# A change to a kernel

A Trainium2 kernel in raw Bass. Each change is traced through the code before it is run; then its result is given, and at the end why.

## The inputs

From the reference program:

~~~python
D_MODEL = 2048
BATCH = 1
SEQ = 256
DEPTH = 1
N_MIXERS = 2
N_HEADS = 16
HEAD_DIM = 128
N_KV_GROUPS = 4
HEADS_PER_GROUP = N_HEADS // N_KV_GROUPS
CMP_BLOCK = 32
CMP_STRIDE = 16
CMP_HIDDEN = 2 * HEAD_DIM
SEL_BLOCK = 64
SEL_TOPK = 16
WINDOW = 512
Q_BLOCK = 128
N_GATES = 3
KV_WIDTH = N_KV_GROUPS * HEAD_DIM
NSA_IN_COLS = N_HEADS * HEAD_DIM + 6 * KV_WIDTH + N_GATES * N_HEADS
REL_BUCKETS = 32
REL_MAX_DIST = 128
SSM_GROUP = 16
SSM_GROUPS = D_MODEL // SSM_GROUP
SSM_STATE = 64
D_FF = ((8 * D_MODEL + 2) // 3 + 255) // 256 * 256
N_NSA_LAYERS = (DEPTH + N_MIXERS - 1) // N_MIXERS
N_S5_LAYERS = DEPTH // N_MIXERS
RMS_EPS = 1e-6
NEG_INF = -1e30
FORCE_SCORE = 1e9
CHUNK = 64
MLSTM_HEADS = 8
MLSTM_WIDTH = D_MODEL
MLSTM_HEAD_DIM = MLSTM_WIDTH // MLSTM_HEADS
QK_CONV_WIDTH = 4
POOL_GROUPS = 4
POOL_WIDTH = D_MODEL // 2
POOL_GROUP_DIM = POOL_WIDTH // POOL_GROUPS
POOL_WINDOWS = (2, 4, 8, 16)
_drawn_inputs = setup_inputs
def setup_inputs(seed=0):
    out = dict(first_inputs(seed))
    for name, value in second_inputs(seed + 1).items():
        if name != "x":
            out[name + "_2"] = value
    return out
def setup_inputs(seed=0):
    import zlib
    import numpy as np
    out = dict(_drawn_inputs(seed))
    spreads = {}
    factors = {'mix_norm_g': 3.259,
     'cmp_pos_k': 7.917,
     'mlstm_i_bias_2': 64.0,
     'qk_conv_b_2': 8.0,
     'mlstm_norm_w_2': 3.088,
     'ffn_norm_g': 4.253,
     'cmp_pos_v': 2.715}
    for name, (base, spread) in spreads.items():
        noise = np.random.default_rng([zlib.crc32(name.encode()), seed]).standard_normal(out[name].shape)
        drawn = base * np.exp(spread * noise) if base else spread * noise
        out[name] = jnp.asarray(drawn.astype(out[name].dtype))
    for name, factor in factors.items():
        out[name] = (out[name] * factor).astype(out[name].dtype)
    return out
~~~

## The kernel

This version passes the check below. Parts that the changes do not touch are left out, as marked.

~~~python
import math
from contextlib import ExitStack, contextmanager
import numpy as np
import concourse.bass as bass
from concourse import mybir
F32 = mybir.dt.float32
F32R = mybir.dt.float32r
ACT = mybir.ActivationFunctionType
ALU = mybir.AluOpType
P = 128
S = 256
D = 2048
TT = S // P
KT = D // P
HEADS, GROUPS, DH = 16, 4, 128
HPG = HEADS // GROUPS
CB, CS = 32, 16
NC = (S - CB) // CS + 1
# ... lines 19 to 21 left out
CH = 2 * DH
MH, MD = 8, 256
# ... lines 24 to 27 left out
BLK, FT = 512, 4
HB, HT = BLK // 2, FT // 2
CC = 1024
NB = KT // 2
ND = FKT // 2
RING = 4
AHEAD = 3
NUP = FF // BLK
# ... lines 36 to 44 stand in the diff
C_ML = C_DOWN + 4 * ND
# ... lines 46 to 59 stand in the diff
O_SEL, O_CMP, O_WIN = 0, TRI, TRI + 32
PCOLS = O_WIN + TRI
Q_CONV, K_CONV, N_W, P_SC, P_W = 0, 20, 40, 44, 46
P_BAND = P_W + TT * PG
CUR = P_BAND + TT * S
MIX, FFN, FINAL, PRE, POST = range(5)
# ... lines 66 to 70 left out
class Pos:
    def __init__(self, base, i=0, n=0):
        if isinstance(i, int):
            base, i, n = base + i * n, 0, 0
        assert n % RING == 0
        self.base, self.i, self.n = base, i, n
    def at(self, j):
        return self.base + j if self.n == 0 else self.i * self.n + (self.base + j)
    def slot(self, j):
        return (self.base + j) % RING
    def lap(self, j):
        lap = (self.base + j) // RING
        return lap if self.n == 0 else self.i * (self.n // RING) + lap
    def exists(self, j):
        return self.n != 0 or self.base + j < CHUNKS
    def after_first_lap(self, j):
        return self.n != 0 or self.base + j >= RING
# ... lines 88 to 90 left out
    def link(self, instruction):
        self.k += 1
        instruction.then_inc(self.done, 1)
        base = self.start + self.k
        self.engine.wait_ge(self.done, base if isinstance(self.i, int) else self.i * self.per + base)
# ... lines 96 to 104 left out
def program(nc, d):
    ctx = ExitStack()
    def sb(name, shape, dt=F32, scope=ctx):
        return scope.enter_context(nc.sbuf_tensor(name, shape, dt))
    def sem(name):
        return ctx.enter_context(nc.semaphore(name))
    raw = [sb(f"raw{n}", [P, CC]) for n in range(RING)]
    w_hl = [sb(f"w_hl{n}", [P, 2, CC], F32R) for n in range(RING)]
    x_hl = sb("x_hl", [P, KT, 2, S], F32R)
# ... lines 114 to 120 left out
    cross = sb("cross", [P, HT, S])
    rms = sb("rms", [P, 5, S + TT])
    rtmp = sb("rtmp", [P, S + TT])
    with ExitStack() as s1:
        k_all = sb("k_all", [P, GROUPS, KC + 2 * S], scope=s1)
        v_sw = sb("v_sw", [P, 2, TT, GROUPS * DH], scope=s1)
        bias = sb("bias", [P, HEADS, S + TT * NC], scope=s1)
        gate = sb("gate", [P, HEADS, 3, TT], scope=s1)
        g_sig = sb("g_sig", [3 * HEADS, S], scope=s1)
        q_t = sb("q_t", [P, HPG, S], scope=s1)
# ... lines 131 to 137 left out
        hid_in = sb("hid_in", [GROUPS * NC, 2, CH], scope=s1)
        hid = sb("hid", [P, 2, 2, GROUPS * NC], scope=s1)
        with ExitStack() as s1a:
            ohd = sb("ohd", [BUCKETS + 1, 2 * S], scope=s1a)
            u_row = sb("u_row", [HEADS, 2 * S], scope=s1a)
# ... lines 143 to 150 stand in the diff
            prob_t = sb("prob_t", [P, 2, TRI], scope=s1c)
            prob_ct = sb("prob_ct", [NC, S], scope=s1c)
            bias_g = sb("bias_g", [P, HPG, S + TT * NC], scope=s1c)
            top = sb("top", [P, 3, TT], scope=s1c)
            ntop = sb("ntop", [P, 3, TT], scope=s1c)
# ... lines 156 to 165 stand in the diff
            cur = sb("cur", [P, CUR], scope=s3a)
            decay = sb("decay", [P, MH, TRI], scope=s3a)
            emm = sb("emm", [P, TT, MH], scope=s3a)
# ... lines 169 to 178 left out
            g_fm = rtmp[0:2 * MH, 0:S]
# ... lines 180 to 197 left out
    sets = [ctx.enter_context(nc.psum_tensor(f"set{n}", [P, 2 * BLK], F32)) for n in range(2)]
    m_01 = ctx.enter_context(nc.psum_tensor("misc01", [P, 2 * BLK], F32))
# ... lines 200 to 202 left out
    hi_ready, lo_ready = sem("hi_ready"), sem("lo_ready")
    chunks_done = sem("chunks_done")
    taken = sem("taken")
    crossed = sem("crossed")
# ... lines 207 to 215 left out
    blk_in_ready, blk_h_ready, blk_ready = sem("blk_in_ready"), sem("blk_h_ready"), sem("blk_ready")
    hid_ready, hid_done, hid_copied, kvc_sum, kvc_ready = sem("hid_ready"), sem("hid_done"), sem("hid_copied"), sem("kvc_sum"), sem("kvc_ready")
# ... lines 218 to 241 left out
    def sums(unit):
        both = sets[unit % 2][:, :].rearrange("p (f m s) -> p f m s", f=HT, m=2)
# ... lines 244 to 246 left out
    def rows(n, count=FT):
        return row(n).unsqueeze(1).to_broadcast([P, count, S])
    def col(n, t):
# ... lines 250 to 255 stand in the diff
            return Pos(C_ML), B_ML
        unit = B_ML + 1 + 2 * b
        return Pos(C_ML + 1 + b * NB, i, NML), (unit + 12 * i if isinstance(i, int) else i * 12 + unit)
    def ml_set(i, b):
        return (B_ML + (0 if isinstance(i, int) and i == 0 and b == 0 else 1)) % 2
    @block.sync
    def _(sp):
        def load(c, slot):
            sp.dma_start(raw[slot][:, :], d["weights"][c]).then_inc(raw_ready[slot], 16)
# ... lines 265 to 269 left out
        with sp.Fori(1, CHUNKS // RING) as i:
            for n in range(RING):
                sp.wait_ge(lo_ready, i * RING + (n - RING + 1))
                load(i * RING + n, n)
        for c in range(CHUNKS // RING * RING, CHUNKS):
            sp.wait_ge(lo_ready, c - RING + 1)
            load(c, c % RING)
        for n, ready, count in ((0, y_ready, 1), (1, y_ready, 2), (2, y2_ready, 1), (3, y_ready, 3)):
            sp.wait_ge(ready, count)
# ... lines 279 to 281 left out
    def _(pool):
        own = Chain(pool, pool_own)
# ... lines 284 to 294 left out
        pool.dma_start(bias[:, :, 0:S], bass.AP(tensor=u_dram.tensor, offset=0,
                                              ap=[[1, P], [2 * S, HEADS], [1, S]])).then_inc(bias_in, 16)
# ... lines 297 to 303 left out
        def group(gi, first=False, last_group=False):
            for n in range(HPG):
# ... lines 306 to 315 left out
                pr, sh = prob[n % 2], share[n % 2]
                for b, t, lo, w in ((1, 0, O_SEL, P), (1, 1, O_SEL + P, S), (0, 0, O_CMP, NC),
                                    (0, 1, O_CMP + 16, NC), (2, 0, O_WIN, P), (2, 1, O_WIN + P, S)):
# ... lines 319 to 325 stand in the diff
        with pool.Fori(1, GROUPS - 1) as gi:
            group(gi)
        group(GROUPS - 1, last_group=True)
        pool.wait_ge(chunks_done, C_ML)
# ... lines 330 to 332 left out
        pool.wait_ge(decay_ready, MH // 2)
# ... lines 334 to 340 left out
        part = y_t[:, 2 * FT:3 * FT, :]
        own.link(g.tensor_tensor(part, part, rows(POST), ALU.mult))
        g.tensor_tensor(part, part, h[:, 2 * FT:3 * FT, :], ALU.add).then_inc(y2_ready, 1)
    @block.scalar
    def _(act):
        own = Chain(act, act_own)
        a = nc.scalar.activation
        def split(at, j):
            if not at.exists(j):
                return
# ... lines 351 to 357 stand in the diff
                act.wait_ge(taken, unit)
            a(dst, src, ACT.Copy).then_inc(crossed, 1)
        def splits(at, count, extras=None, unit=None, the_set=0):
            for j in range(count):
                split(at, j + AHEAD)
                if unit is not None and j == count // 2:
                    take_cross(at.at(j), unit, sums(the_set)[1], cross[:, :, :])
                if extras and j in extras:
                    extras[j]()
            if unit is not None:
                take_cross(at.at(count), unit + 1, sums(the_set + 1)[1], cross[:, :, :])
        def operand(kt, n):
            gain = gain2[:, kt] if n is None else gains[:, n, kt]
            a(x_hl[:, kt, 0, :], h[:, kt, :], ACT.Copy, scale=gain).then_inc(xh_ready, 1)
# ... lines 372 to 380 left out
        for n in range(4):
# ... lines 382 to 386 left out
            for kt in range(4 * n, 4 * n + 4):
                operand(bass.ds(kt, 1), MIX)
        def square_x(n):
            square(x_sq[n], h[:, 4 * n:4 * n + 4, :], None).then_inc(sq_ready, 1)
        splits(Pos(C_KV), NB, {n: lambda n=n: square_x(n) for n in range(4)} | {7: lambda: root(MIX, 1)}, B_KV)
        splits(Pos(C_KV + NB), NB, None, B_KV + 2)
# ... lines 393 to 415 stand in the diff
            for b, t, lo, w in ((1, 0, O_SEL, P), (1, 1, O_SEL + P, S), (0, 0, O_CMP, NC),
                                (0, 1, O_CMP + 16, NC), (2, 0, O_WIN, P), (2, 1, O_WIN + P, S)):
                last = a(pr[:, lo:lo + w], pr[:, lo:lo + w], ACT.Exp, bias=ntop[:, b, t:t + 1],
                         accum_out=total[n % 2][:, b, t:t + 1])
            last.then_inc(exps_done, 1)
        def take_pt(gi, n):
# ... lines 422 to 427 left out
            a(prob_ct[:, P:S], m[3][0:NC, TRI:BLK], ACT.Copy).then_inc(pt_ready, 1)
        def attention(gi, slot):
            n = slot // 2
            if slot % 2 == 0:
                if real(gi, n - 2):
                    take_pt(gi, n - 2)
                if real(gi, n - 1):
# ... lines 435 to 441 stand in the diff
        def out_operand(n):
            for f in range(FT):
# ... lines 444 to 451 left out
        def up(i, first):
# ... lines 453 to 457 left out
            a(f_hl[:, bass.ds(i * FT, FT), 0, :], f_b[:, :, :], ACT.Copy).then_inc(fh_ready, 1)
# ... lines 459 to 473 left out
        def zg_sigmoid(i):
            act.wait_ge(taken, i * 12 + (B_ML + 13))
            a(t2[:, :, :], t1[:, :, :], ACT.Sigmoid).then_inc(zg_sig, 1)
        def ya_high(i):
            act.wait_ge(ya_made, i + 1)
            a(ya_hl[:, bass.ds(i * FT, FT), 0, :], hn, ACT.Copy).then_inc(yah_ready, 1)
        def mlstm(i, first):
# ... lines 481 to 483 left out
                root(PRE, 4)
            act.wait_ge(taken, ml_block(i, 0)[1] + 2)
# ... lines 486 to 492 stand in the diff
                a(g_t[:, 1, :, :], g_t[:, 1, :, :], ACT.Ln, bias=1.0).then_inc(g2_log, 1)
            def yb_high():
                act.wait_ge(yb_made, i + 1)
                a(yb_hl[:, bass.ds(i * 2, 2), 0, :], t2[:, 2:4, :], ACT.Copy).then_inc(ybh_ready, 1)
# ... lines 497 to 499 left out
            def decays(pair):
                act.wait_ge(decay_arg, 1)
                for k in (2 * pair, 2 * pair + 1):
                    for t in range(TT):
                        part = decay[:, k, t * P:(t + 1) * P + t * P]
# ... lines 505 to 513 left out
            def take_pmt(n):
                act.wait_ge(mpt_done, i * 2 + (n + 1))
                a(pm_t[:, :], m[1][:, 0:TRI], ACT.Copy).then_inc(mpt_ready, 1)
# ... lines 517 to 530 left out
        def merge(i, extras=None):
# ... lines 532 to 540 left out
            a(m_hl[:, bass.ds(i * FT, FT), 0, :], m_t[:, :, :], ACT.Copy).then_inc(mh2_ready, 1)
# ... lines 542 to 562 left out
    def _(dve):
        own = Chain(dve, dve_own)
        v = nc.vector
        tt, stt = v.tensor_tensor, v.scalar_tensor_tensor
        def split(at, j):
# ... lines 568 to 575 stand in the diff
                    urgent[j]()
                split(at, j + AHEAD)
                if half and j == count // 2:
                    dve.wait_ge(chunks_done, at.at(count // 2))
                    half()
                if extras and j in extras:
                    extras[j]()
            dve.wait_ge(chunks_done, at.at(count))
        def psum(number):
            return sets[number % 2][:, :].rearrange("p (f s) -> p f s", f=FT)
        def summed(dst, unit, the_set, no_cross):
            dve.wait_ge(crossed, unit + (1 - no_cross))
            return tt(dst, sums(the_set)[0], cross[:, :, :], ALU.add)
        def halves(dst):
            return [dst[:, h * HT:(h + 1) * HT, :] for h in range(2)]
        def operand(kt, n, count):
            gain = gain2[:, kt] if n is None else gains[:, n, kt]
            dve.wait_ge(xh_ready, count)
            stt(x_hl[:, kt, 1, :], h[:, kt, :], gain, x_hl[:, kt, 0, :].bitcast(F32),
                ALU.mult, ALU.subtract).then_inc(x_ready, 1)
        def variance(count, bank=0, width=S + TT):
            dve.wait_ge(stats_sum, count)
            own.link(v.tensor_scalar(rtmp[:, 0:width], m[bank][:, 0:width], 1.0 / D, EPS, ALU.mult, ALU.add))
            v.reciprocal(rtmp[:, 0:width], rtmp[:, 0:width]).then_inc(var_ready, 1)
# ... lines 600 to 621 left out
        def take(unit, the_set, no_cross, dst, norm, scale=None):
# ... lines 623 to 627 left out
        def take_block(at, unit, the_set, no_cross, dst, norm, scale=None, free=None, **steps):
            low, high = halves(dst)
            def take_low():
                if free:
                    dve.wait_ge(*free)
                take(unit, the_set, no_cross, low, norm, scale)
            splits(at, NB, half=take_low, **steps)
            take(unit + 1, the_set + 1, no_cross, high, norm, scale)
        def take_tokens(number, dsts, norm, width=BLK):
            for t in range(TT):
                last = v.tensor_scalar(dsts[t], sets[number % 2][:, t * width:t * width + dsts[t].shape[-1]],
                                       col(norm, t), None, ALU.mult)
            last.then_inc(taken, 1)
        def relative():
            dve.wait_ge(rel_done, 1)
            v.tensor_copy(u_row[:, :], m[3][0:HEADS, :]).then_inc(u_ready, 1)
        def first_half():
            dve.wait_ge(u_out, 16)
            summed(kv_c[:, 0, 0:HT, :], B_KV, B_KV, 0).then_inc(taken, 1)
# ... lines 647 to 649 left out
        splits(Pos(C_KV), NB, {1: relative, 2: lambda: add_x_squares(0, 1, 2), 4: lambda: add_x_squares(2, 3, 4),
                               5: all_x_squares, 7: lambda: variance(1)}, half=first_half)
        own.link(summed(kv_c[:, 0, HT:, :], B_KV + 1, B_KV + 1, 0))
        dve.wait_ge(rms_ready, 1)
# ... lines 654 to 659 stand in the diff
                if n == 0:
                    dve.wait_ge(small_in, 80)
                for half in range(2):
                    src = kv_c[:, n, :, :].rearrange("p g (c l) -> p l g c", l=CS)[:, :, :, half:half + NC]
                    tt(blk_in[:, half * CS:(half + 1) * CS, :, :], src,
                       pos[:, n, half * CS:(half + 1) * CS].unsqueeze(2).unsqueeze(3)
# ... lines 666 to 675 stand in the diff
                dst = k_all[:, half * HT:(half + 1) * HT, KC:].rearrange("p g (t n s) -> p g n t s", t=TT, n=2)[:, :, n, :, :]
                dve.wait_ge(crossed, unit + 1)
                own.link(tt(dst, sums(unit)[0].rearrange(split_in_two, t=TT),
                            cross[:, :, :].rearrange(split_in_two, t=TT), ALU.add))
# ... lines 680 to 691 stand in the diff
            for t in range(TT):
                last = v.tensor_copy(gate[:, :, :, t],
                                     m[0][:, t * 48:(t + 1) * 48].rearrange("p (b h) -> p h b", b=3))
            own.link(last)
# ... lines 696 to 705 stand in the diff
                          m[2][:, 0:4 * GROUPS * NC]).then_inc(hid_copied, 1)
        def compressed():
            dve.wait_ge(kvc_sum, 1)
            v.tensor_copy(k_all[:, :, 0:NC], m[0][:, 0:GROUPS * NC].rearrange("p (g c) -> p g c", g=GROUPS))
            v.tensor_copy(v_c[:, :, :].rearrange("p g d -> p (g d)"), m[1][0:NC, :]).then_inc(kvc_ready, 1)
        def mask_scores(gi, n):
# ... lines 712 to 723 left out
            whole = m_01[:, :].rearrange("p (t s) -> p t s", t=TT)
# ... lines 725 to 747 left out
        def take_head(gi, n):
            head = gi * HPG + n
            dve.wait_ge(o_done, head + 1)
            halves = "p (t s) -> p t s"
            src = m[1][:, 0:S].rearrange(halves, t=TT)[:, :, ::-1]
            high = o_hl[:, bass.ds(head, 1), 0, :].rearrange("p a (t s) -> p (a t) s", t=TT)
            low = o_hl[:, bass.ds(head, 1), 1, :].rearrange("p a (t s) -> p (a t) s", t=TT)
            own.link(v.tensor_copy(high, src))
            tt(low, src, high.bitcast(F32), ALU.subtract).then_inc(o_ready, 1)
        def heads_out(gi, slots=NB):
# ... lines 758 to 760 left out
                make_share(gi, n - 1)
            if real(gi, n):
                mask_scores(gi, n)
# ... lines 764 to 774 stand in the diff
            tt(h[:, kts, :], sums(number)[1], h[:, kts, :], ALU.add).then_inc(taken, 1)
        def out_operands(n, count):
            dve.wait_ge(taken, count)
            for f in range(FT):
                operand(bass.ds(n * FT + f, 1), FFN, n * FT + (KT + f + 1))
        def out_block(n):
            kts = bass.ds(n * FT, FT)
            tt(h[:, kts, :], psum(B_OUT + n), h[:, kts, :], ALU.add).then_inc(taken, 1)
            out_operands(n, B_OUT + n + 1)
        def first_out():
            dve.wait_ge(chunks_done, C_OUT + 14)
# ... lines 786 to 791 left out
        for n in (2, 3):
            unit = B_OUT + 2 * n - 2
            splits(Pos(C_OUT, n, NB), NB, {1: h_squares(n - 1)},
                   half=lambda n=n, unit=unit: add_to_h(unit, bass.ds(n * FT, HT)))
            add_to_h(unit + 1, bass.ds(n * FT + HT, HT))
            out_operands(n, unit + 2)
        def up(i, first):
            if first:
                splits(Pos(C_UP), NB, {1: h_squares(3), 4: lambda: variance(2)}, half=lambda: summed(
                    f_a[:, 0:HT, :], B_UP, B_UP, NO_CROSS_UP).then_inc(taken, 1))
# ... lines 802 to 814 left out
            kts = bass.ds(i * FT, FT)
            tt(f_hl[:, kts, 1, :], f_b[:, :, :], f_hl[:, kts, 0, :].bitcast(F32), ALU.subtract).then_inc(f_ready, 1)
# ... lines 817 to 821 left out
        for j in range(4):
            unit = B_DOWN + 2 * j
            splits(Pos(C_DOWN + j * ND), ND, final_squares(j - 1) if j else None,
                   half=lambda unit=unit, j=j: add_to_h(unit, bass.ds(j * FT, HT)))
            add_to_h(unit + 1, bass.ds(j * FT + HT, HT))
            dve.wait_ge(taken, unit + 2)
# ... lines 828 to 835 left out
        def zg_times_z(i):
            dve.wait_ge(taken, i * 12 + (B_ML + 13))
# ... lines 838 to 841 left out
        def ya_low(i):
            dve.wait_ge(yah_ready, i + 1)
            kts = bass.ds(i * FT, FT)
            tt(ya_hl[:, kts, 1, :], hn, ya_hl[:, kts, 0, :].bitcast(F32), ALU.subtract).then_inc(ya_ready, 1)
        def mlstm(i, first):
            at, number = ml_block(i, 0)
            the_set = ml_set(i, 0)
            def scale_tokens(dst):
                return [v.tensor_scalar(dst[:, t, :], dst[:, t, :], col(PRE, t), None, ALU.mult) for t in range(TT)][-1]
            if first:
                splits(at, NB, final_squares(3) | {6: lambda: variance(4), 7: second_variance}, half=lambda: summed(
                    t1[:, 0:2, :], number, the_set, NO_CROSS_ML).then_inc(taken, 1))
                own.link(summed(t1[:, 2:4, :], number + 1, the_set + 1, NO_CROSS_ML))
                dve.wait_ge(rms_ready, 4)
                own.link(tt(rms[:, PRE, :], rms[:, PRE, :], rms[:, FINAL, :], ALU.mult))
                scale_tokens(t1)
                tt(t1[:, 2:4, :], t1[:, 2:4, :], rows(PRE, 2), ALU.mult).then_inc(taken, 1)
# ... lines 859 to 864 stand in the diff
                    own.link(summed(t1[:, 0:2, :], number, the_set, NO_CROSS_ML))
                    scale_tokens(t1).then_inc(taken, 1)
                splits(at, NB, {0: lambda: zg_times_z(i - 1), 1: lambda: zg_times_sigmoid(i - 1), 3: lambda: ya_low(i - 1)},
                       half=take_u)
                take(number + 1, the_set + 1, NO_CROSS_ML, t1[:, 2:4, :], PRE)
# ... lines 870 to 879 left out
            def log_forget():
                dve.wait_ge(g2_log, 1)
                stt(g_t[:, 0, :, :], g_pre[:, :, MH:2 * MH], 0.0, g_t[:, 1, :, :], ALU.min, ALU.subtract).then_inc(g2_f, 1)
            def cumulated():
# ... lines 884 to 886 left out
                tt(g_t[:, 2, :, :], g_pre[:, :, 0:MH], sums, ALU.subtract).then_inc(g_ready, 1)
            def row_copy():
                dve.wait_ge(g_row_done, 1)
                v.tensor_copy(g_row, m[2][0:MH, 0:S]).then_inc(g_row_ready, 1)
            def arguments(pair):
                dve.wait_ge(g_bc_done, 1)
                for k in (2 * pair, 2 * pair + 1):
                    src = m[pair][:, (k % 2) * S:(k % 2) * S + S]
                    for t in range(TT):
                        part = slice(t * P, (t + 1) * P + t * P)
# ... lines 897 to 916 left out
            def yb_low():
                dve.wait_ge(ybh_ready, i + 1)
                kts = bass.ds(i * 2, 2)
                tt(yb_hl[:, kts, 1, :], t2[:, 2:4, :], yb_hl[:, kts, 0, :].bitcast(F32), ALU.subtract).then_inc(yb_ready, 1)
# ... lines 921 to 941 left out
            if first:
                extras = {0: z_silu, 1: gate_inputs, 2: take_pooled, 3: log_forget, 4: together(take_mixed, cumulated),
                          6: together(yb_low, row_copy)}
            else:
                extras = {0: z_silu, 2: take_pooled, 4: take_mixed, 6: yb_low}
# ... lines 947 to 1019 left out
        def merge(i, extras=None):
# ... lines 1021 to 1034 left out
            tt(m_t[:, :, :], m_a[:, :, :], m_b[:, :, :], ALU.add).then_inc(mg_made, 1)
            dve.wait_ge(mh2_ready, i + 1)
            kts = bass.ds(i * FT, FT)
            tt(m_hl[:, kts, 1, :], m_t[:, :, :], m_hl[:, kts, 0, :].bitcast(F32), ALU.subtract).then_inc(m_ready, 1)
# ... lines 1039 to 1041 left out
        def out_taken(n, half):
            kt = n * FT + half * HT
            unit = B_WO + 2 * n + half
            summed(out_t[:, kt:kt + HT, :], unit, unit, NO_CROSS_ML).then_inc(taken, 1)
        def first_layer_out(kt):
            stt(h[:, kt, :], h[:, kt, :], gains[:, FINAL, kt:kt + 1], row(FINAL), ALU.mult, ALU.mult)
        for n in range(4):
            splits(Pos(C_WO + n * NB), NB, {j: lambda kt=n * FT + j: first_layer_out(kt) for j in range(FT)} |
                   ({5: lambda n=n: add_squares(sq, 0, 16 + n, n == 1)} if n else {}),
                   half=lambda n=n: out_taken(n, 0))
            out_taken(n, 1)
        variance(5, width=S)
        dve.wait_ge(rms_ready, 5)
        for n in (0, 1, 3):
            dve.wait_ge(y_scaled, n + 1)
            part = y_t[:, n * FT:(n + 1) * FT, :]
            own.link(tt(part, part, rows(POST), ALU.mult))
            tt(part, part, h[:, n * FT:(n + 1) * FT, :], ALU.add).then_inc(y_ready, 1)
    @block.tensor
    def _(pe):
        mm = nc.tensor.matmul
        def await_set(number):
            if isinstance(number, int):
                if number > 1:
                    pe.wait_ge(taken, number - 1)
            else:
                pe.wait_ge(taken, number - 1)
        def block_features(at, j, out, hl, kts, first):
            pe.wait_ge(lo_ready, at.at(j) + 1)
# ... lines 1071 to 1080 left out
        def block_tokens(at, j, out, hl, kts, first):
            pe.wait_ge(lo_ready, at.at(j) + 1)
            w = w_hl[at.slot(j)]
            for k, kt in enumerate(kts):
                for t in range(TT):
                    o = out[:, t * BLK:(t + 1) * BLK]
                    c = slice(k * BLK, (k + 1) * BLK)
                    x = slice(t * P, (t + 1) * P)
                    mm(o, hl[:, kt, 0, x], w[:, 0, c], start=first and k == 0, stop=False, skip_group_check=True)
                    mm(o, hl[:, kt, 0, x], w[:, 1, c], start=False, stop=False, skip_group_check=True)
                    last = mm(o, hl[:, kt, 1, x], w[:, 0, c], start=False, stop=True, skip_group_check=True)
            return last
        def unit_features(at, j, out, hl, kts, first, low_first):
            w = w_hl[at.slot(j)]
            tiles = [(k, kt, f) for k, kt in enumerate(kts) for f in range(HT)]
            def high():
                for k, kt, f in tiles:
                    c = slice(k * HB + f * P, k * HB + (f + 1) * P)
                    last = mm(out[:, f * 2 * S:(f + 1) * 2 * S], w[:, 0, c], hl[:, kt, :, :], start=first and k == 0, stop=low_first,
                              skip_group_check=True)
                return last
            def low():
                pe.wait_ge(lo_ready, at.at(j) + 1)
# ... lines 1104 to 1113 left out
        def unit_tokens(at, j, out, hl, kts, first, low_first):
            w = w_hl[at.slot(j)]
            tiles = [(k, kt, t) for k, kt in enumerate(kts) for t in range(TT)]
            pe.wait_ge(lo_ready, at.at(j) + 1)
            def high():
# ... lines 1119 to 1122 left out
            def low():
# ... lines 1124 to 1130 left out
            high()
            return low()
        def chunk(at, j, wait, emit):
            pe.wait_ge(hi_ready, at.at(j) + 1)
# ... lines 1135 to 1159 stand in the diff
            return lambda kt: (x_ready, count + kt + 1)
        pe.wait_ge(ones_ready, 1)
        for _ in range(WARM_UP):
            mm(m[3][:, 0:P], ones[:, :], ones[:, :], start=True, stop=True)
        def relative():
            pe.wait_ge(small_in, 80)
            pe.wait_ge(consts, 1)
            mm(m[3][0:HEADS, :], rel[:, :], ohd[:, :], start=True, stop=True).then_inc(rel_done, 1)
        def stats(k, bank, count):
            pe.wait_ge(stats_ready, count)
            mm(m[bank][:, 0:S], ones[:, :], stat[:, k, :], start=True, stop=True)
            for t in range(TT):
                last = mm(m[bank][:, S + t:S + t + 1], stat[:, k, t * P:(t + 1) * P], ones[:, 0:1], start=True, stop=True)
            last.then_inc(stats_sum, 1)
# ... lines 1174 to 1206 stand in the diff
            pe.wait_ge(hid_ready, 2)
            for n in range(2):
                for f in range(2):
                    o = (n * 2 + f) * GROUPS * NC
# ... lines 1211 to 1213 left out
        def compressed():
# ... lines 1215 to 1222 left out
        def scores(gi, n):
            if n == 0:
                pe.wait_ge(taken, gi * 2 + (B_Q + 2))
# ... lines 1226 to 1234 left out
            mm(m[1][:, K1:K1 + P], q0, keys[:, KC + P:K1], start=True, stop=True).then_inc(scores_done, 1)
        def transposes(gi, n):
# ... lines 1237 to 1245 left out
            tr(m[3][0:NC, TRI:BLK], pr[:, O_CMP + 16:O_CMP + 16 + NC], ident[:, :]).then_inc(pt_done, 1)
        def values(gi, n):
# ... lines 1248 to 1257 left out
            mm(m[1][:, 0:S], v_cg[:, :], prob_ct[:, :], start=False, stop=True).then_inc(o_done, 1)
        def attention(gi, slot):
# ... lines 1260 to 1263 left out
            else:
                if real(gi, n - 2):
                    values(gi, n - 2)
                if real(gi, n - 1):
# ... lines 1268 to 1274 stand in the diff
        def heads_ready(kt):
            return (o_ready, kt + 1)
        await_set(B_OUT)
        at, slot = Pos(C_OUT), 0
        for block_no, j0, count in ((0, 0, 6), (1, 0, 6), (0, 6, 2), (1, 6, 2)):
            for j in range(j0, j0 + count):
                kts = (2 * j, 2 * j + 1)
                if (block_no, j) == (1, 0):
                    await_set(B_OUT + 1)
# ... lines 1284 to 1290 left out
        def up(i, first):
            gemm(Pos(C_UP, i, 2 * NB), i * 4 + B_UP, B_UP, ready=operand_ready(KT) if first else None,
                 steps={3: lambda: stats(0, 0, 5)} if first else None)
# ... lines 1294 to 1297 left out
        with pe.Fori(0, 2) as i:
            for b in range(2):
                gemm(Pos(C_DOWN + b * ND, i, 2 * ND), i * 4 + (B_DOWN + 2 * b), B_DOWN, n=ND, hl=f_hl,
                     ready=(lambda kt: (f_ready, kt // FT + 1)) if b == 0 else None)
        def mlstm(i, first):
            at, number = ml_block(i, 0)
            def norms():
                stats(0, 0, 13)
                stats(1, 1, 13)
            gemm(at, number, ml_set(i, 0), emit=(unit_tokens, unit_features),
# ... lines 1308 to 1314 stand in the diff
                    last = nc.tensor.transpose(m[3][:, t * 2 * MH:(t + 1) * 2 * MH], g_fm[:, t * P:(t + 1) * P],
                                               ident[0:2 * MH, 0:2 * MH])
                last.then_inc(gt_done, 1)
            def pooled():
                pe.wait_ge(taken, number + 1)
# ... lines 1320 to 1336 left out
            def forget_sums():
# ... lines 1338 to 1340 left out
                mm(m[3][:, MH:2 * MH], tri, g_t[:, 0, 1, :], start=False, stop=True).then_inc(f_done, 1)
# ... lines 1342 to 1353 left out
            gemm(ml_block(i, 1)[0], ml_block(i, 1)[1], ml_set(i, 1),
                 steps={1: pooled, 3: mixed} | ({0: gate_inputs, 4: forget_sums, 5: g_rows} if first else {}))
# ... lines 1356 to 1388 left out
            def head_squares(n):
# ... lines 1390 to 1392 left out
                mm(m[3][:, 0:S], ones[:, :], t2[:, 2 * n, :], start=True, stop=True).then_inc(mn_done, 1)
            gemm(ml_block(i, 4)[0], ml_block(i, 4)[1], ml_set(i, 4),
                 steps={1: lambda: head_scores(0), 3: lambda: head_transposes(0), 4: lambda: head_values(0),
                        5: lambda: head_scores(1), 7: lambda: head_transposes(1)})
            gemm(ml_block(i, 5)[0], ml_block(i, 5)[1], ml_set(i, 5),
                 steps={1: lambda: head_values(1), 2: lambda: head_squares(0), 5: lambda: head_squares(1)})
# ... lines 1399 to 1401 left out
        with pe.Fori(0, 4) as i:
            gemm(Pos(C_MG, i, NMG), i * 8 + B_MG, B_MG)
            gemm(Pos(C_MG + NB, i, NMG), i * 8 + (B_MG + 2), B_MG)
            gemm(Pos(C_MG + 2 * NB, i, NMG), i * 8 + (B_MG + 4), B_MG, hl=ya_hl,
                 ready=lambda kt: (ya_ready, kt // FT + 1))
            gemm(Pos(C_MG + 3 * NB, i, NMG), i * 8 + (B_MG + 6), B_MG, n=NB // 2, hl=yb_hl,
                 ready=lambda kt: (yb_ready, kt // 2 + 1))
        with pe.Fori(0, 2) as i:
            for b in range(2):
                gemm(Pos(C_WO + b * NB, i, 2 * NB), i * 4 + (B_WO + 2 * b), B_WO, hl=m_hl,
                     ready=(lambda kt: (m_ready, kt // FT + 1)) if b == 0 else None)
# ... lines 1413 to 1450 left out
def blocks(w):
    k, n = w.shape
    return w.reshape(k // (2 * P), 2, P, n // BLK, BLK).transpose(3, 0, 2, 1, 4).reshape(n // BLK, k // (2 * P), P, CC)
def halves(w):
    k, n = w.shape
    return w.reshape(k // (4 * P), 4, P, n // BLK, 2, HB).transpose(3, 4, 0, 2, 1, 5).reshape(n // BLK, k // (2 * P), P, CC)
def lay_out(a):
    def vec(x):
        return x.reshape(-1, P).T
    w_in = a["nsa_w_in"][0]
# ... lines 1461 to 1474 stand in the diff
    up = a["ffn_w_in"][0]
    gate_part, value_part = halves(up[:, :FF]), halves(up[:, FF:])
    for j in range(NUP):
        stream += [gate_part[j], value_part[j]]
    stream += list(halves(a["ffn_w_out"][0]))
    w2 = a["w_in_2"][0]
    at = 0
    cols = {}
    for name, width in (("q", D), ("k", D), ("v", D), ("o", D), ("z", D), ("gates", 2 * MH), ("u", len(POOLS) * PG),
                        ("zb", len(POOLS) * PG), ("ga", D), ("gb", D)):
# ... lines 1485 to 1506 left out
    ], axis=2)
# ... lines 1508 to 1529 left out
~~~

## The check

Each version is built for the chip and then run in the instruction-level simulator with its race detector on. The run must end, and the outputs must be finite and agree with the reference within bounds. A version can fail by a data race, a semaphore race, a deadlock, NaN or inf, wrong values, a read of memory that it has not written, or a refusal by the build. The simulator fills memory that was never written with NaN and refuses most reads of bytes that still belong to an earlier tile. The race detector takes semaphore waits and drains, with what follows from them, as order. Queue order serves between TensorE's matmuls and transposes, except in the row-tile case below; on another engine it does not order a compute instruction's write after an earlier compute instruction's read, whatever the distance. It also counts as data races, when nothing orders them, two engines on one PSUM bank and 32-partition quadrant, reads included; two matmuls from different row tiles of one tiling mode into one bank and quadrant; and two Pool instructions in which different Q7 cores both read or both write the same 16 partitions, the cores being counted from each operand's start partition. A wait on an engine's compute instruction covers its earlier compute instructions. Most reads of SBUF or PSUM bytes last written under another tensor's name are refused, padding included.

## Change 1, to the kernel above

~~~diff
--- before.py
+++ after.py
@@ -36,9 +36,9 @@
 NML = 6 * NB
 NMG = 3 * NB + NB // 2
 C_KV = 0
-C_G1 = C_KV + 6 * NB
-C_CMP = C_G1 + 1
-C_Q = C_CMP + 2 * NB
+C_G1 = C_KV + 4 * NB
+C_VC = C_G1 + 1
+C_Q = C_VC + 4 * NB
 C_OUT = C_Q + 4 * NB
 C_UP = C_OUT + 4 * NB
 C_DOWN = C_UP + 2 * NUP * NB
@@ -46,14 +46,16 @@
 C_MG = C_ML + 1 + 4 * NML
 C_WO = C_MG + 4 * NMG
 CHUNKS = C_WO + 4 * NB
-B_KV, B_G1, B_CMP, B_Q = 0, 10, 11, 13
+NARROW = (C_G1, C_ML + NB)
+B_KV, B_G1, B_VC, B_Q = 0, 8, 9, 13
 B_OUT = B_Q + 2 * GROUPS
 B_UP = B_OUT + 6
 B_DOWN = B_UP + 4 * NUP
 B_ML = B_DOWN + 8
 B_MG = B_ML + 1 + 4 * 12
 B_WO = B_MG + 4 * 8
-NO_CROSS_G1, NO_CROSS_UP, NO_CROSS_ML = 2, 8, 16
+NO_CROSS_Q, NO_CROSS_UP, NO_CROSS_ML = 2, 8, 16
+LOW = 64
 TRI = P + S
 KC = 16
 K1 = KC + S
@@ -143,8 +145,7 @@
         with ExitStack() as s1b:
             kv_c = sb("kv_c", [P, 2, GROUPS, S], scope=s1b)
             blk_in = sb("blk_in", [P, CB, GROUPS, NC], scope=s1b)
-            blk_hi = sb("blk_hi", [P, 2, CB, GROUPS * NC], F32R, scope=s1b)
-            blk_lo = sb("blk_lo", [P, 2, CB, GROUPS * NC], F32R, scope=s1b)
+            blk_hl = sb("blk_hl", [P, 2, CB, LOW + GROUPS * NC], F32R, scope=s1b)
         with ExitStack() as s1c:
             o_hl = sb("o_hl", [P, HEADS, 2, S], F32R, scope=s1c)
             prob = [sb(f"prob{n}", [P, PCOLS], scope=s1c) for n in range(2)]
@@ -156,10 +157,12 @@
             total = [sb(f"total{n}", [P, 3, TT], scope=s1c) for n in range(2)]
             share = [sb(f"share{n}", [P, 3, TT], scope=s1c) for n in range(2)]
     with ExitStack() as s2:
+        f_lead = sb("f_lead", [P, 8], scope=s2)
         f_hl = sb("f_hl", [P, FKT, 2, S], F32R, scope=s2)
         f_a = sb("f_a", [P, FT, S], scope=s2)
         f_b = sb("f_b", [P, FT, S], scope=s2)
     with ExitStack() as s3:
+        ya_lead = sb("ya_lead", [P, 8], scope=s3)
         ya_hl = sb("ya_hl", [P, KT, 2, S], F32R, scope=s3)
         yb_hl = sb("yb_hl", [P, 2 * len(POOLS), 2, S], F32R, scope=s3)
         with ExitStack() as s3a:
@@ -250,6 +253,12 @@
         return rms[:, n, S + t:S + t + 1]
     def flat(ap):
         return ap.rearrange("p a b -> p (a b)")
+    def parts(at, j):
+        w, whole = w_hl[at.slot(j)], raw[at.slot(j)][:, :]
+        if at.n == 0 and at.at(j) in NARROW:
+            both = w[:, :, :].rearrange("p a c -> p (a c)").rearrange("p (k a c) -> p k a c", k=KT, a=2)
+            return both[:, :, 0, :], both[:, :, 1, :], whole.rearrange("p (k c) -> p k c", k=KT)
+        return w[:, 0, :], w[:, 1, :], whole
     block = ctx.enter_context(nc.Block())
     def ml_block(i, b):
         if isinstance(i, int) and i == 0 and b == 0:
@@ -319,7 +328,7 @@
                     last = g.tensor_tensor(pr[:, lo:lo + w], pr[:, lo:lo + w],
                                            sh[:, b, t:t + 1].to_broadcast([P, w]), ALU.mult)
                 last.then_inc(probs_ready, 1)
-        pool.wait_ge(taken, B_G1)
+        pool.wait_ge(taken, B_Q)
         pool.wait_ge(kvc_ready, 1)
         load_bias(0)
         group(0, first=True)
@@ -351,7 +360,8 @@
             act.wait_ge(raw_ready[at.slot(j)], (at.lap(j) + 1) * 16)
             if at.after_first_lap(j):
                 act.wait_ge(chunks_done, at.at(j) - (RING - 1))
-            a(w_hl[at.slot(j)][:, 0, :], raw[at.slot(j)][:, :], ACT.Copy).then_inc(hi_ready, 1)
+            high, _, whole = parts(at, j)
+            a(high, whole, ACT.Copy).then_inc(hi_ready, 1)
         def take_cross(done, unit, src, dst):
             act.wait_ge(chunks_done, done)
             if not isinstance(unit, int) or unit > 0:
@@ -393,23 +403,21 @@
         for n in range(2):
             def blk_high(n=n):
                 act.wait_ge(blk_in_ready, 2 * n + 2)
-                a(blk_hi[:, n, :, :].rearrange("p l c -> p (l c)"),
-                  blk_in[:, :, :, :].rearrange("p l g c -> p (l g c)"), ACT.Copy).then_inc(blk_h_ready, 1)
+                a(blk_hl[:, n, :, 0:GROUPS * NC], blk_in[:, :, :, :].rearrange("p l g c -> p l (g c)"),
+                  ACT.Copy).then_inc(blk_h_ready, 1)
             splits(Pos(C_KV + 2 * NB, n, NB), NB, {2: blk_high}, B_KV + 4 + 2 * n)
-        for n in range(2):
-            splits(Pos(C_KV + 4 * NB, n, NB), NB)
         def gate_sigmoid():
             act.wait_ge(taken, B_G1 + 1)
             a(g_sig[:, :], g_sig[:, :], ACT.Sigmoid).then_inc(gates_sig, 1)
+        def hidden_gelu(n):
+            act.wait_ge(taken, B_VC + 2 * n + 2)
+            a(hid_in[:, n, :], hid_in[:, n, :], ACT.Gelu_apprx_tanh).then_inc(hid_ready, 1)
         splits(Pos(C_G1), 1)
-        take_cross(C_G1 + 1, B_G1, sets[B_G1 % 2][0:3 * HEADS, S:2 * S], cross[0:3 * HEADS, 0, :])
-        gate_sigmoid()
+        take_cross(C_G1 + 1, B_G1, sets[B_G1 % 2][LOW:LOW + 3 * HEADS, 0:S], cross[0:3 * HEADS, 0, :])
         for n in range(2):
-            splits(Pos(C_CMP + n * NB), NB)
-            take_cross(C_CMP + (n + 1) * NB, B_CMP + n, sets[(B_CMP + n) % 2][0:GROUPS * NC, CH:2 * CH],
+            splits(Pos(C_VC + 2 * n * NB), 2 * NB, {2: lambda: hidden_gelu(0)} if n else {1: gate_sigmoid})
+            take_cross(C_VC + 2 * (n + 1) * NB, B_VC + 2 * n, m[3 - n][LOW:LOW + GROUPS * NC, 0:CH],
                        cross[0:GROUPS * NC, 0, :])
-            act.wait_ge(taken, B_CMP + n + 1)
-            a(hid_in[:, n, :], hid_in[:, n, :], ACT.Gelu_apprx_tanh).then_inc(hid_ready, 1)
         def exps(gi, n):
             act.wait_ge(masked, gi * HPG + (n + 1))
             pr = prob[n % 2]
@@ -435,7 +443,7 @@
                     exps(gi, n - 1)
         def attentions(gi, slots=NB):
             return {s: lambda s=s: attention(gi, s) for s in range(slots)}
-        splits(Pos(C_Q), NB, None, B_Q, B_Q)
+        splits(Pos(C_Q), NB, {0: lambda: hidden_gelu(1)}, B_Q, B_Q)
         splits(Pos(C_Q + NB), NB, attentions(0), B_Q + 2, B_Q)
         with act.Fori(1, GROUPS - 1) as gi:
             splits(Pos(C_Q + NB, gi, NB), NB, attentions(gi), gi * 2 + (B_Q + 2), B_Q)
@@ -486,7 +494,7 @@
             a(t2[:, 0:2, :], t1[:, 2:4, :], ACT.Sigmoid).then_inc(z_sig, 1)
             if first:
                 splits(Pos(C_ML + NB), 1)
-                take_cross(C_ML + NB + 1, B_ML + 2, sets[(B_ML + 2) % 2][0:2 * MH, S:2 * S], cross[0:2 * MH, 0, :])
+                take_cross(C_ML + NB + 1, B_ML + 2, sets[(B_ML + 2) % 2][LOW:LOW + 2 * MH, 0:S], cross[0:2 * MH, 0, :])
             def softplus():
                 act.wait_ge(g2_pre, 1)
                 own.link(a(g_t[:, 1, :, :], g_t[:, 0, :, :], ACT.Exp))
@@ -568,8 +576,8 @@
             if not at.exists(j):
                 return
             dve.wait_ge(hi_ready, at.at(j) + 1)
-            s = at.slot(j)
-            tt(w_hl[s][:, 1, :], raw[s][:, :], w_hl[s][:, 0, :].bitcast(F32), ALU.subtract).then_inc(lo_ready, 1)
+            high, low, whole = parts(at, j)
+            tt(low, whole, high.bitcast(F32), ALU.subtract).then_inc(lo_ready, 1)
         def splits(at, count, extras=None, urgent=None, half=None):
             for j in range(count):
                 if urgent and j in urgent:
@@ -654,6 +662,7 @@
         dve.wait_ge(taken, B_KV + 1)
         tt(kv_c[:, 0, :, :], kv_c[:, 0, :, :], rows(MIX), ALU.mult).then_inc(taken, 1)
         take_block(Pos(C_KV + NB), B_KV + 2, B_KV, 0, kv_c[:, 1, :, :], MIX)
+        v.memset(blk_hl[:, :, :, GROUPS * NC:LOW].bitcast(F32), 0.0)
         for n in range(2):
             def blk_input(n=n):
                 dve.wait_ge(taken, B_KV + 2 * n + 2)
@@ -666,10 +675,8 @@
                        .to_broadcast([P, CS, GROUPS, NC]), ALU.add).then_inc(blk_in_ready, 1)
             def blk_low(n=n):
                 dve.wait_ge(blk_h_ready, n + 1)
-                tt(blk_lo[:, n, :, :].rearrange("p l c -> p (l c)"),
-                   blk_in[:, :, :, :].rearrange("p l g c -> p (l g c)"),
-                   blk_hi[:, n, :, :].rearrange("p l c -> p (l c)").bitcast(F32),
-                   ALU.subtract).then_inc(blk_ready, 1)
+                tt(blk_hl[:, n, :, LOW:], blk_in[:, :, :, :].rearrange("p l g c -> p l (g c)"),
+                   blk_hl[:, n, :, 0:GROUPS * NC].bitcast(F32), ALU.subtract).then_inc(blk_ready, 1)
             def take_keys(half, n=n):
                 unit = B_KV + 4 + 2 * n + half
                 split_in_two = "p g (t s) -> p g t s"
@@ -680,12 +687,10 @@
                 tt(dst, dst, rows(MIX, HT).rearrange(split_in_two, t=TT), ALU.mult).then_inc(taken, 1)
             splits(Pos(C_KV + (2 + n) * NB), NB, {1: blk_input, 3: blk_low}, half=lambda: take_keys(0))
             take_keys(1)
-        for n in range(2):
-            splits(Pos(C_KV + (4 + n) * NB), NB)
-            take_tokens(B_KV + 8 + n, [v_sw[:, n, t, :] for t in range(TT)], MIX)
         splits(Pos(C_G1), 1)
-        dve.wait_ge(crossed, B_G1 + 1 - NO_CROSS_G1)
+        dve.wait_ge(crossed, B_G1 + 1)
         own.link(tt(g_sig[:, ::-1], sets[B_G1 % 2][0:3 * HEADS, 0:S], cross[0:3 * HEADS, 0, :], ALU.add))
+        own.link(tt(g_sig[:, ::-1], sets[B_G1 % 2][0:3 * HEADS, S:2 * S], g_sig[:, ::-1], ALU.add))
         tt(g_sig[:, ::-1], g_sig[:, ::-1], rms[0:3 * HEADS, MIX, 0:S], ALU.mult).then_inc(taken, 1)
         def gates_out():
             dve.wait_ge(gates_done, 1)
@@ -696,10 +701,11 @@
             tt(gate[:, :, 0, :], gate[:, :, 0, :], valid[:, :].unsqueeze(1).to_broadcast([P, HEADS, TT]),
                ALU.mult).then_inc(gates_ready, 1)
         for n in range(2):
-            splits(Pos(C_CMP + n * NB), NB, {5: gates_out} if n == 0 else None)
-            dve.wait_ge(crossed, B_CMP + n + 1 - NO_CROSS_G1)
-            tt(hid_in[:, n, :], sets[(B_CMP + n) % 2][0:GROUPS * NC, 0:CH], cross[0:GROUPS * NC, 0, :],
-               ALU.add).then_inc(taken, 1)
+            splits(Pos(C_VC + 2 * n * NB), 2 * NB, None if n else {8: gates_out})
+            take_tokens(B_VC + n, [v_sw[:, n, t, :] for t in range(TT)], MIX)
+            dve.wait_ge(crossed, B_G1 + 2 + n)
+            own.link(tt(hid_in[:, n, :], m[3 - n][0:GROUPS * NC, 0:CH], cross[0:GROUPS * NC, 0, :], ALU.add))
+            tt(hid_in[:, n, :], m[3 - n][0:GROUPS * NC, CH:2 * CH], hid_in[:, n, :], ALU.add).then_inc(taken, 1)
         def hidden():
             dve.wait_ge(hid_done, 1)
             v.tensor_copy(hid[:, :, :, :].rearrange("p n f c -> p (n f c)"),
@@ -764,11 +770,11 @@
         def softmaxes(gi, slots=NB):
             return {2 * n + 1: lambda n=n: softmax_step(gi, n) for n in range(slots // 2)}
         q_scale = DH ** -0.5
-        take_block(Pos(C_Q), B_Q, B_Q, NO_CROSS_G1, q_t[:, :, ::-1], MIX, q_scale, extras={3: hidden, 5: compressed})
-        take_block(Pos(C_Q + NB), B_Q + 2, B_Q, NO_CROSS_G1, q_t[:, :, ::-1], MIX, q_scale,
+        take_block(Pos(C_Q), B_Q, B_Q, NO_CROSS_Q, q_t[:, :, ::-1], MIX, q_scale, extras={3: hidden, 5: compressed})
+        take_block(Pos(C_Q + NB), B_Q + 2, B_Q, NO_CROSS_Q, q_t[:, :, ::-1], MIX, q_scale,
                    extras=heads_out(0), urgent=softmaxes(0))
         with own.loop(1, GROUPS - 1, 4 * HPG + 2) as gi:
-            take_block(Pos(C_Q + NB, gi, NB), gi * 2 + (B_Q + 2), B_Q, NO_CROSS_G1, q_t[:, :, ::-1], MIX, q_scale,
+            take_block(Pos(C_Q + NB, gi, NB), gi * 2 + (B_Q + 2), B_Q, NO_CROSS_Q, q_t[:, :, ::-1], MIX, q_scale,
                        extras=heads_out(gi), urgent=softmaxes(gi))
         def add_to_h(number, kts):
             own.link(tt(h[:, kts, :], sums(number)[0], h[:, kts, :], ALU.add))
@@ -859,6 +865,7 @@
                 splits(Pos(C_ML + NB), 1)
                 dve.wait_ge(crossed, B_ML + 3 - NO_CROSS_ML)
                 own.link(tt(g_fm[:, :], sets[(B_ML + 2) % 2][0:2 * MH, 0:S], cross[0:2 * MH, 0, :], ALU.add))
+                own.link(tt(g_fm[:, :], sets[(B_ML + 2) % 2][0:2 * MH, S:2 * S], g_fm[:, :], ALU.add))
                 tt(g_fm[:, :], g_fm[:, :], rms[0:2 * MH, PRE, 0:S], ALU.mult).then_inc(taken, 1)
             else:
                 def take_u():
@@ -1135,25 +1142,27 @@
             if wait:
                 pe.wait_ge(*wait)
             emit().then_inc(chunks_done, 1)
-        def unit(at, j0, number, the_set, n, ready, hl, emit, steps):
-            await_set(number)
+        def unit(at, j0, number, the_set, n, ready, hl, emit, steps, first_wait=None):
+            if first_wait is not None:
+                pe.wait_ge(taken, first_wait)
+            else:
+                await_set(number)
             for j in range(n):
                 kts = range(4 * j, 4 * j + 4)
                 chunk(at, j0 + j, ready(kts[-1]) if ready else None,
                       lambda: emit(at, j0 + j, sets[the_set % 2], hl, kts, j == 0, j % 2 == 1))
                 if steps and j0 + j in steps:
                     steps[j0 + j]()
-        def gemm(at, number, the_set, n=NB, ready=None, hl=x_hl, emit=(unit_features, unit_features), steps=None):
+        def gemm(at, number, the_set, n=NB, ready=None, hl=x_hl, emit=(unit_features, unit_features), steps=None,
+                 first_wait=None):
             for half in range(2):
                 unit(at, half * (n // 2), number + half, the_set + half, n // 2, ready if half == 0 else None, hl,
-                     emit[half], steps)
-        def narrow(at, out, width):
+                     emit[half], steps, first_wait if half == 0 else None)
+        def narrow(at, out):
             pe.wait_ge(lo_ready, at.at(0) + 1)
-            w = w_hl[at.slot(0)]
+            w = w_hl[at.slot(0)][:, :, :].rearrange("p a c -> p (a c)")
             for kt in range(KT):
-                c = slice(kt * width, (kt + 1) * width)
-                mm(out[0:width, 0:2 * S], w[:, 0, c], x_hl[:, kt, :, :], start=kt == 0, stop=False, skip_group_check=True)
-                last = mm(out[0:width, S:2 * S], w[:, 1, c], x_hl[:, kt, 0, :], start=False, stop=kt == KT - 1,
+                last = mm(out[:, 0:2 * S], w[:, kt * 2 * LOW:(kt + 1) * 2 * LOW], x_hl[:, kt, :, :], start=kt == 0, stop=kt == KT - 1,
                           skip_group_check=True)
             last.then_inc(chunks_done, 1)
         def operand_ready(count):
@@ -1174,33 +1183,28 @@
         for n in range(4):
             gemm(Pos(C_KV + n * NB), B_KV + 2 * n, B_KV, ready=operand_ready(0) if n == 0 else None,
                  steps={1: relative, 6: lambda: stats(0, 0, 1)} if n == 0 else None)
-        for n in range(2):
-            await_set(B_KV + 8 + n)
-            at = Pos(C_KV + (4 + n) * NB)
-            for j in range(NB):
-                chunk(at, j, None, lambda: block_tokens(at, j, sets[(B_KV + n) % 2], x_hl, (2 * j, 2 * j + 1), j == 0))
         await_set(B_G1)
-        narrow(Pos(C_G1), sets[B_G1 % 2], 3 * HEADS)
+        narrow(Pos(C_G1), sets[B_G1 % 2])
         def gates():
             pe.wait_ge(gates_sig, 1)
             for t in range(TT):
                 last = nc.tensor.transpose(m[0][:, t * 48:(t + 1) * 48], g_sig[:, (1 - t) * P:(2 - t) * P],
                                            ident[0:3 * HEADS, 0:3 * HEADS])
             last.then_inc(gates_done, 1)
+        def compression(at, j, out, n, kts):
+            pe.wait_ge(lo_ready, at.at(j) + 1)
+            w = w_hl[at.slot(j)]
+            for k, kt in enumerate(kts):
+                last = mm(out, blk_hl[:, n, kt, :], w[:, :, k * CH:(k + 1) * CH], start=kt == 0, stop=kt == CB - 1,
+                          skip_group_check=True)
+            last.then_inc(chunks_done, 1)
         for n in range(2):
-            await_set(B_CMP + n)
-            out = sets[(B_CMP + n) % 2][0:GROUPS * NC, 0:2 * CH]
-            at = Pos(C_CMP + n * NB)
+            pe.wait_ge(taken, B_G1 + n)
+            at = Pos(C_VC + 2 * n * NB)
             pe.wait_ge(blk_ready, n + 1)
             for j in range(NB):
-                pe.wait_ge(lo_ready, at.at(j) + 1)
-                w = w_hl[at.slot(j)]
-                for k in range(4):
-                    kt, c = 4 * j + k, slice(k * CH, (k + 1) * CH)
-                    mm(out, blk_hi[:, n, kt, :], w[:, :, c], start=kt == 0, stop=False, skip_group_check=True)
-                    last = mm(out[:, CH:2 * CH], blk_lo[:, n, kt, :], w[:, 0, c], start=False, stop=kt == CB - 1,
-                              skip_group_check=True)
-                last.then_inc(chunks_done, 1)
+                chunk(at, 2 * j, None, lambda: block_tokens(at, 2 * j, sets[(B_VC + n) % 2], x_hl, (2 * j, 2 * j + 1), j == 0))
+                compression(at, 2 * j + 1, m[3 - n][0:LOW + GROUPS * NC, :], n, range(4 * j, 4 * j + 4))
                 if n == 0 and j == 3:
                     gates()
         def hidden():
@@ -1268,7 +1272,7 @@
                     transposes(gi, n - 1)
         def attentions(gi, slots=NB):
             return {s: lambda s=s: attention(gi, s) for s in range(slots)}
-        gemm(Pos(C_Q), B_Q, B_Q, steps={2: hidden, 4: compressed})
+        gemm(Pos(C_Q), B_Q, B_Q, steps={2: hidden, 4: compressed}, first_wait=B_VC + 1)
         gemm(Pos(C_Q + NB), B_Q + 2, B_Q, steps=attentions(0))
         with pe.Fori(1, GROUPS - 1) as gi:
             gemm(Pos(C_Q + NB, gi, NB), gi * 2 + (B_Q + 2), B_Q, steps=attentions(gi))
@@ -1308,7 +1312,7 @@
                  ready=operand_ready(2 * KT) if first else None, steps={5: norms} if first else None)
             if first:
                 await_set(B_ML + 2)
-                narrow(Pos(C_ML + NB), sets[(B_ML + 2) % 2], 2 * MH)
+                narrow(Pos(C_ML + NB), sets[(B_ML + 2) % 2])
             def gate_inputs():
                 pe.wait_ge(taken, B_ML + 3)
                 for t in range(TT):
@@ -1461,14 +1465,15 @@
     kvw = HEADS * DH
     k_width = GROUPS * DH
     part = [w_in[:, kvw + n * k_width:kvw + (n + 1) * k_width] for n in range(6)]
-    stream = [halves(part[n])[0] for n in (0, 1, 2, 4)] + [blocks(part[n])[0] for n in (3, 5)]
+    stream = [halves(part[n])[0] for n in (0, 1, 2, 4)]
     def gate_chunk(w):
-        out = np.zeros((1, P, CC), np.float32)
-        out[0, :, :KT * w.shape[1]] = w.reshape(KT, P, w.shape[1]).transpose(1, 0, 2).reshape(P, -1)
-        return out
+        out = np.zeros((1, P, KT, LOW), np.float32)
+        out[0, :, :, :w.shape[1]] = w.reshape(KT, P, w.shape[1]).transpose(1, 0, 2)
+        return out.reshape(1, P, CC)
     stream.append(gate_chunk(w_in[:, kvw + 6 * k_width:]))
-    for name in ("cmp_w1_k", "cmp_w1_v"):
-        stream.append(a[name][0].reshape(NB, 4, P, CH).transpose(0, 2, 1, 3).reshape(NB, P, CC))
+    for n, name in ((3, "cmp_w1_k"), (5, "cmp_w1_v")):
+        compress = a[name][0].reshape(NB, 4, P, CH).transpose(0, 2, 1, 3).reshape(NB, P, CC)
+        stream.append(np.stack([blocks(part[n])[0], compress], axis=1).reshape(2 * NB, P, CC))
     stream += list(halves(w_in[:, :kvw]))
     o = blocks(a["nsa_w_out"][0][:, :2 * BLK])
     stream += [o[0][:6], o[1][:6], o[0][6:], o[1][6:], *halves(a["nsa_w_out"][0][:, 2 * BLK:])]
~~~

### Trace

1. The diff, in order.
- Constants: C_G1 48→32, C_VC=33, C_Q=33+32=65 (as before: 49+16). B_G1=8, B_VC=9, B_Q=13 (as before). NARROW and LOW=64 are new, and NO_CROSS_G1 becomes NO_CROSS_Q.
- SBUF: blk_hl [P,2,32,124] replaces blk_hi and blk_lo; f_lead and ya_lead are 32 B each.
- parts() gives an interleaved w_hl view for the narrow chunks.
- Pool: the wait on `taken` becomes B_Q.
- ACT: split, blk_high, G1 cross from partition 64, merged V/compression loop, gelu moved into extras, ML gate cross from 64.
- DVE: split, memset, blk_low, G1 in three ops, merged loop, ML gate in three ops.
- PE: first_wait, narrow with M=128, compression into m[3] and m[2].
- Host: gate chunk padded to 64 columns; V and compression chunks interleaved.

2. Stream against chunk numbers. Four `halves` blocks give 32 chunks, the gate is chunk 32, and `np.stack(..., axis=1).reshape(2 * NB, P, CC)` gives V, cmp, V, cmp for 16 chunks, twice: 65 in all = C_Q. PE takes V at 2j and compression at 2j+1 from base 33+16n. Part 3 goes with cmp_w1_k and part 5 with cmp_w1_v, matching v_sw[:, n] and blk_hl[:, n]. C_Q is unchanged, so later slots and laps are unchanged.

3. Does every split of a narrow chunk see the narrow layout? Chunk 32 is split from Pos(24) at j=5, as 24+8. An integer i sets n=0, so `at.n == 0 and at.at(j) in NARROW` holds in both ACT and DVE. C_ML+8 is split from Pos(C_ML), also n=0. Neither is reached through a Pos with n≠0. View: 16·2·64 = 2048 = 2·CC; raw is 16·64 = 1024. Shapes agree, and every column is written, because the host pads with zeros. Closed.

4. Narrow arithmetic. The stationary slice `kt * 2 * LOW:(kt + 1) * 2 * LOW` holds hi in columns 0-63 and lo in 64-127. Moving is [hi|lo] of x, 512 columns, one bank. Rows 0-47 hold wh·xh in 0:S and wh·xl in S:2S; rows 64-111 hold wl·xh in 0:S. ACT copies rows 64.. columns 0:S to cross; DVE adds cross, then S:2S. All three products are present. The ML gate does the same with 16 rows. Each DVE op has at most one PSUM input, and `own.link` puts a wait between dependent ops, which the Trainium skill (VectorE, on DRAIN) says a same-engine read-after-write needs. Closed.

5. Compression arithmetic. blk_hl[:, n, kt, :] has hi in 0:60, zeros in 60:64 and lo in 64:124. Moving `w[:, :, k * CH:(k + 1) * CH]` is 2×256=512. Rows 0:60 give h·wh and h·wl; rows 64:124, 0:CH give l·wh. DVE adds these three. k runs 0..3 in each of 8 chunks, kt 0..31, with start only at kt=0 and stop at 31. V accumulates in other banks, so its start flags cannot clear the bits in m[3] or m[2]: the PSUM page limits the clearing to one bank. Closed.

6. Who writes columns 60:64 of blk_hl? `v.memset(blk_hl[:, :, :, GROUPS * NC:LOW].bitcast(F32), 0.0)` covers both n, on DVE before the blk_ready increments, and PE waits `blk_ready, n + 1`. The wait covers earlier DVE work. The bitcast keeps the element size, zero is exact in either format, and the region starts at 240 B, aligned. Whether the builder wants an F32R producer for it is not printed; this is a residual risk. Bytes of s1a (4096) lie under kv_c (8192), so the memset does not touch them.

7. `taken` by hand. KV leaves 8, G1 9, V0 10, hid0 11, V1 12, hid1 13.
- PE n=0 waits 8 and writes set 1, last used by unit 7. PE n=1 waits 9 and writes set 0, last used by G1.
- m[3] held the relative product, read into u_row before taken reached 8. m[2] is reused by hidden, which waits `hid_ready, 2`, after both reads.
- Q's first unit uses set 13%2=1, last read by take_tokens 0, which makes 10: `first_wait=B_VC + 1` is 10. The second half waits await_set(14), so 13, covering set 0. Closed.

8. `crossed` by hand. KV 8, G1 9, the two compression crosses 10 and 11. DVE waits B_G1+1=9, then B_G1+2+n = 10, 11. Q waits 13+1-2=12. The count of uncrossed units remains 2, so later offsets hold. ACT overwrites cross after taken 8, 9, 11 and 13; each covers the DVE read of the preceding contents. Closed.

9. Is there a cycle of waits?
- gate_sigmoid runs in ACT at j=1 after splitting chunk 37, which needs chunks_done 34. PE finishes chunk 33 with only taken≥8 and blk_ready. DVE reaches taken 9 after crossed 9, posted before this loop.
- PE gates follow chunk 40 and need gates_sig, already possible. DVE gates_out at j=8 first splits chunk 44, whose hi needs chunks_done 41, reached before gates.
- hidden_gelu(0) at n=1, j=2 waits 11; DVE reaches it once chunk 48 is done and crossed is 10, both earlier.
- hidden_gelu(1) at Q j=0 waits 13, reached after chunks_done 65 and crossed 11. PE hidden at step 2 then gets hid_ready 2; DVE hidden at 3 follows. No cycle.

10. Bank conflicts. While ACT reads m[3] rows 64:124, DVE may read set 1, another bank, and PE writes set 0 and m[2]. DVE touches m[3] only after crossed≥10. The G1 read of set 0 by ACT precedes crossed 9, and PE is in set 1 and m[3]. PE gates write m[0], whose earlier stats were read long before. ACT source starting at partition 64 with 48, 60 or 16 partitions stays within 128. Closed.

11. blk_in reuse: ACT's n=0 read is covered by blk_h_ready. DVE's own read in blk_low is covered by the `own.link` waits in take_keys before blk_input(1). hid_in halves are disjoint, so gelu of one does not meet the add of the other.

12. Space and aliases. blk_hl is 31744 B against 30720. The s1b scope is 8192+7680+31744=47616 B; s1c already has 32768+6400+3072+1024+4576=47840 B before its small tensors, so s1b is not the peak. The leads add 32 B to s2 and s3; their whole totals cannot be formed, as declarations are left out. They only shift f_hl and ya_hl, whose first writes come long after the s1 tensors are read. Pool's wait of 13 is posted before kvc_ready, so it is reachable and stricter.

13. No fault follows from the printed lines. The riskiest new access is Q's early write into set 1, closed by `first_wait=B_VC + 1` = 10 with take_tokens(B_VC) as the tenth increment. What remains is the F32 memset feeding an F32R operand, and the small growth in space. The forecast is a pass.

Verdict before the run: it passes the check (chance of passing: 83 in 100).

### Result

The version passed the check. It also gave the right result on a Trainium2 chip.

## Why change 1 passed

A near version failed with a data race:

~~~text
RaceCondition: Single-core race (core 0)
READ(blk_hl) without proper synchronization with prior op WRITE(blk_hl) which is DVE instruction #83, but this READ is only synchronized with DVE instructions through #82.
Prior Instruction I-2882 : DVE Memset out=[dt.float32@blk_hl_set+60:[[7936, 128], [124, 64], [1, 4]]] mode=Const constant=0 
Current Instruction I-6089 :  PE Matmult wait:S[lo_ready]>=35 out=[dt.float32@misc3_set:[[512, 124], [1, 512]]] in=[dt.float32r@w_hl2_set:[[2048, 128], [1024, 2], [1, 256]], dt.float32r@blk_hl_set:[[7936, 128], [1, 124]]] start_tensor_calc=True stop_tensor_calc=False tile_size=(128, 128) tile_position=(0, 0) 
~~~

From that version to this one:

~~~diff
--- before.py
+++ after.py
@@ -663,4 +663,5 @@
         tt(kv_c[:, 0, :, :], kv_c[:, 0, :, :], rows(MIX), ALU.mult).then_inc(taken, 1)
         take_block(Pos(C_KV + NB), B_KV + 2, B_KV, 0, kv_c[:, 1, :, :], MIX)
+        v.memset(blk_hl[:, :, :, GROUPS * NC:LOW].bitcast(F32), 0.0)
         for n in range(2):
             def blk_input(n=n):
@@ -687,5 +688,4 @@
             splits(Pos(C_KV + (2 + n) * NB), NB, {1: blk_input, 3: blk_low}, half=lambda: take_keys(0))
             take_keys(1)
-        v.memset(blk_hl[:, :, :, GROUPS * NC:LOW].bitcast(F32), 0.0)
         splits(Pos(C_G1), 1)
         dve.wait_ge(crossed, B_G1 + 1)
~~~

PE multiplies with `blk_hl[:, n, kt, :]`, all 124 columns. Columns 60 to 63 come from the memset alone, so it must be ordered before PE's first compression matmul. In this version `v.memset(blk_hl[:, :, :, GROUPS * NC:LOW].bitcast(F32), 0.0)` precedes `blk_input` and `blk_low` on DVE. `blk_low` ends in `.then_inc(blk_ready, 1)`, and PE does `pe.wait_ge(blk_ready, n + 1)` before the compression chunks. By the check's stated rule, a wait on an engine's compute instruction covers its earlier compute instructions, so the memset is covered for both n.

The near version has the memset after the second `take_keys(1)`. The message names the pair: the DVE Memset is #83, and PE's Matmult into misc3, with `wait:S[lo_ready]>=35`, is synchronized only through #82. That is chunk 34, the first compression chunk. Its low part is already split at j=7 of the splits from 24 (24+7+3), before the memset. PE's other waits, `taken` at 8 and `blk_ready` at 1, also rest on earlier DVE work; #82 is likely the last `take_keys` product. The next `lo_ready` increment, 36, comes only after the memset. Nothing PE waits for includes it.

The simulator and the chip runs both passed for this version. The near version on a chip: not run.

The trace in hindsight. The forecast was right. Step 6 decided it: it sets the memset "before the blk_ready increments" against PE's wait, which is the edge that the near version lacks.

Step 9 is false in "with only taken≥8 and blk_ready": chunk 33 also waits for `hi_ready` 34 and `lo_ready` 34, both posted by earlier splits, so no cycle follows. Step 10 is false in "DVE touches m[3] only after crossed≥10": `relative` copies m[3] into `u_row` during the first block, as step 7 itself says.

Step 13 ranked Q's `first_wait` as riskiest; its values, 10 and set 1, recount correctly. The result settles the open doubts in steps 6 and 12: the F32 memset feeding an F32R operand builds, and the space suffices. Step 12 could not form whole totals, because declarations are left out. It is also false in "They only shift f_hl and ya_hl": the leads are declared first in s2 and s3, so `f_a`, `f_b`, `yb_hl` and the s3a tensors move by 32 B too.

To carry over. When separate operands are packed into one buffer with a padding gap, find the write that fills the gap and check that it stands before the increment the reading engine actually waits for. A later split's `lo_ready` does not help when the reader's chunk was split ahead of the fill.
